# A change to a kernel

A Trainium2 kernel in raw Bass. Each change is traced through the code before it is run; then its result is given, and at the end why.

## The inputs

From the reference program:

~~~python
D_MODEL = 1024
BATCH = 1
SEQ = 512
DEPTH = 2
MEM_LEN = 256
EPS = 1e-6
SSM_HEADS = 16
SSM_HEAD_DIM = 64
D_SSM = SSM_HEADS * SSM_HEAD_DIM
SSM_GROUPS = 4
SSM_STATE = 128
SSM_CONV = 4
SSM_CHUNK = 128
CONV_CH = D_SSM + 2 * SSM_GROUPS * SSM_STATE
MLA_HEADS = 16
QK_NOPE = 64
QK_ROPE = 32
V_DIM = 64
Q_LORA = 384
KV_LORA = 256
D_ATTN = MLA_HEADS * V_DIM
ROPE_THETA = 10000.0
Q_BLOCK = 128
D_MIX = D_SSM + D_ATTN
_O1 = D_SSM
_O2 = _O1 + CONV_CH
_O3 = _O2 + SSM_HEADS
_O4 = _O3 + Q_LORA
_O5 = _O4 + KV_LORA
D_IN = _O5 + QK_ROPE
IN_SPLITS = (_O1, _O2, _O3, _O4, _O5)
MEM_HEADS = 4
MEM_HEAD_DIM = D_MODEL // MEM_HEADS
D_FF = 2816
FFN_CONV = 3
CTX_LEN = 256
GRID_W = 64
N_MIXERS = 3
HEAD_DIM = 64
N_HEADS = D_MODEL // HEAD_DIM
N_KV_HEADS = max(1, N_HEADS // 4)
NA_WIN_H = 8
NA_WIN_W = 16
NA_QCOLS = 16
NA_KCOLS = NA_QCOLS + NA_WIN_W
SWA_RADIUS = 128
D_FF_2 = ((8 * D_MODEL // 3 + 127) // 128) * 128
CONV_W = 3
RMS_EPS = 1e-6
NEG_INF = -1e30
def setup_inputs(seed=0):
    out = dict(first_inputs(seed))
    for name, value in second_inputs(seed + 1).items():
        if name != "x":
            out[name + "_2"] = value
    return out
def setup_inputs(seed=0):
    import zlib
    import numpy as np
    out = dict(_drawn_inputs(seed))
    spreads = {}
    factors = {'ssm_norm': 3.758,
     'q_norm': 4.401,
     'attn_out_norm': 3.351,
     'norm_mem_q': 8.0,
     'norm_mem_kv': 8.0,
     'norm_ffn': 3.464,
     'ffn_conv_b': 3.363,
     'g_attn_2': 8.0,
     'g_ffn_2': 6.501,
     'na_g_q_2': 8.0,
     'na_g_k_2': 8.0,
     'na_rpb_2': 6.698,
     'swa_g_q_2': 8.0,
     'swa_g_k_2': 8.0,
     'swa_sink_2': 8.0,
     'ffn_conv_b_2': 6.983}
    for name, (base, spread) in spreads.items():
        noise = np.random.default_rng([zlib.crc32(name.encode()), seed]).standard_normal(out[name].shape)
        drawn = base * np.exp(spread * noise) if base else spread * noise
        out[name] = jnp.asarray(drawn.astype(out[name].dtype))
    for name, factor in factors.items():
        out[name] = (out[name] * factor).astype(out[name].dtype)
    return out
~~~

## The kernel

This version passes the check below. Parts that the changes do not touch are left out, as marked.

~~~python
from contextlib import ExitStack
import numpy as np
import concourse.bass as bass
from concourse import mybir
F32 = mybir.dt.float32
F32R = mybir.dt.float32r
I32 = mybir.dt.int32
ALU = mybir.AluOpType
ACT = mybir.ActivationFunctionType
AX = mybir.AxisListType
P = 128
SEQ, CTX, DM = 512, 256, 1024
LAYERS = 2
KD = DM // P
# ... lines 15 to 18 left out
XBC = (SSM_HEADS * SSM_DIM + 2 * GROUPS * STATE) // P
TAPS = 4
NOPE, ROPE, VD = 64, 32, 64
QL, KVL = 384 // P, 256 // P
# ... lines 23 to 25 left out
FF = 2816 // P
FTAPS = 3
HEADS, HD, KV_HEADS = 16, 64, 4
# ... lines 29 to 69 left out
    at, tile, split, chunk = {}, 0, 0, 0
# ... lines 71 to 79 left out
    at, n = {}, 0
    def add(name, k):
        nonlocal n
        at[name] = n
# ... lines 84 to 94 left out
CONST_NAMES = ["ident", "ones", "blocks", "causal", "anti", "lower", "rot"]
# ... lines 96 to 98 left out
N_CONST = SIN_AT + SEQ
MLA_SCALE = (NOPE + ROPE) ** -0.5
def build(nc, a_stream, a_x, a_mem, a_ctx, a_pos, a_cols, a_const, a_bias, a_mod, a_out):
    L, n_tiles = place_linears()
    COL, n_cols = columns()
    with ExitStack() as stack:
# ... lines 105 to 129 left out
        const = sb("const", [P, N_CONST])
# ... lines 131 to 143 left out
        sum_t = sb("sum_t", [P, 2 * QB])
        mixed_t = sb("mixed_t", [P, QB])
        pair_of_ones = sb("pair_of_ones", [P, KD, 2])
        root_t = sb("root_t", [P, QB])
        var_t = sb("var_t", [P, QB])
        inv_t = sb("inv_t", [P, 2, QB])
        decay_a = sb("decay_a", [16, 1])
        nsink = sb("nsink", [P, HEADS])
        h_parts, ctx_parts, hc_parts = rounded("h", [P, KD, SEQ]), rounded("ctx", [P, KD, CTX]), rounded("hc", [P, KD, CTX])
        quarters_parts, lines_parts = rounded("quarters", [P, 4, SEQ]), rounded("lines", [P, 5, SEQ])
        arena_parts, sq_parts, rstd_parts = rounded("arena", [P, ARENA]), rounded("sq", [P, 4, SEQ]), rounded("rstd", [P, SEQ])
        ps = stack.enter_context(nc.psum_tensor("ps", [P, 8, 512], F32))
        psf = ps[:, :, :].rearrange("p b n -> p (b n)")
        def cut(at, *shape, of=arena):
            n = int(np.prod(shape))
            assert at + n <= ARENA
            v = of[:, at:at + n]
            return v if len(shape) == 1 else v.rearrange(
                "p (" + " ".join("abc"[:len(shape)]) + ") -> p " + " ".join("abc"[:len(shape)]),
                **{k: s for k, s in zip("abc", shape)})
        def cut_parts(at, *shape):
            return cut(at, *shape, of=arena_parts)
        def K(name):
            return const[:, CONST_AT[name]:CONST_AT[name] + P]
        def col(key, i=0):
            return cols[:, bass.ds(COL[key] + i, 1)] if not isinstance(i, int) else cols[:, COL[key] + i:COL[key] + i + 1]
        ident, ones = K("ident"), K("ones")
        xbc = cut(0, XBC, SEQ)
        z = cut(8192, KD, SEQ)
        w_high, w_rest = cut_parts(18432, 2, TILE), cut_parts(20480, 2, TILE)
        small = cut(12288, SMALL, SEQ)
        qT = cut(15872, 4, SEQ)
        kT = cut(17920, 4, SEQ)
        vT = cut(19968, 2 * QB, V1)
        dt_raw = small[:, QL + KVL, :]
# ... lines 179 to 184 stand in the diff
        def row_of(k):
            return spare[k // 4][0:16, k % 4, :]
        cbm = spare[0]
        btok = hc[:, 0:6, :].rearrange("p a b -> p (a b)").rearrange("p (g c n) -> p g c n", g=GROUPS, c=3)
        ecs, mdec_of = sq, [cut(18432, 4, SEQ), conv]
        cs_h = [prob[:, 0, 0:512], prob[:, 1, 0:512], probT[:, 0, 0:512], probT[:, 1, 0:512]]
        mod_tile = [spare[0][:, 0:2, :], spare[0][:, 2:4, :], sq[:, 0:2, :], sq[:, 2:4, :]]
        mod_acc = [ps[:, 5 + v, :] for v in range(2)]
        mod_whole = [spare[1][:, v, :] for v in range(2)]
        m_in = cut(14336, KD, MEM)
        m_h, m_rest = cut_parts(16384, KD, MEM), cut_parts(12288, KD, MEM)
        m_q = cut(4096, KD, SEQ)
        m_k = cut(8192, KD, MEM)
        m_v = cut(10240, 2, DM)
        glu = cut(0, FF, SEQ)
        g_high = [quarters_parts[:, 2 * i:2 * i + 2, :] for i in range(2)]
        g_rest = [cut_parts(15360 + 1024 * i, 2, SEQ) for i in range(2)]
        def chunks_at(at):
            return [cut_parts(at + k * SEQ, SEQ) for k in range(KD)]
        last512 = cut_parts(ARENA - SEQ, SEQ)
        rest_mix = [quarters_parts[:, k, :] for k in range(4)] + chunks_at(15872)[:4]
        rest_mq, rest_ffn, rest_ssm = chunks_at(0), chunks_at(FF * SEQ), chunks_at(4096)
        o_high, oc_high, z_high = cut_parts(0, KD, SEQ), cut_parts(16384, KD, CTX), cut_parts(8192, KD, SEQ)
        rest_na = [quarters_parts[:, k, :] for k in range(4)] + [lines_parts[:, k, :] for k in range(3)] + [last512]
        rest_na_ctx = [cut_parts(12288 + k * CTX, CTX) for k in range(KD)]
        rest_ctx = [lines_parts[:, k // 2, k % 2 * CTX:(k % 2 + 1) * CTX] for k in range(6)] + [last512[:, :CTX], last512[:, CTX:]]
        pre_up = chunks_at(4096), chunks_at(8192)[:6] + chunks_at(15360)[:2]
        pre_small = chunks_at(11264), [t[:, 2 * i:2 * i + 2, :].rearrange("p a b -> p (a b)") for t in (ctx_parts, hc_parts) for i in range(4)]
        q2 = cut(0, KD, SEQ)
        k2 = cut(4096, KD, SEQ + CTX)
        v2 = cut(10240, 6, DM)
        v2_swa = cut(7168, 6, KV_HEADS * HD)
        qc2 = cut(16384, KD, CTX)
        v2_shifted = nc.alloc_sbuf_tensor_at("v2_shifted", [P, 3, DM], F32, offset=place["rstd"])
        na_prob = [quarters[:, 2 * s:2 * s + 2, :].rearrange("p a b -> p (a b)") for s in range(2)]
        na_probT = [cut(20480 + 1024 * s, 1024) for s in range(2)]
        swa_prob = [cut(8704 + 1024 * s, 1024) for s in range(2)]
        swa_probT = [cut(11264 + 1024 * s, 1024) for s in range(3)]
        bias_of = [t[:, :, :].rearrange("p a b -> p (a b)").rearrange("p (a b k) -> p a b k", a=2, b=QB) for t in (sq, conv)]
        S = {}
        for name in ("mem_in", "pos_in", "cols_in", "const_in", "tables_in", "ctx_in", "stored", "tile_used", "lin_free",
                     "sq_ready", "sq_added", "norm_mm", "mixed", "squared_gain", "final_done", "turned_sum", "spread", "var_ready", "std_ready", "newton", "rstd_ready", "normed", "modded",
                     "conv_base", "conv_tap", "xbc_ready", "silu_ready", "glu_ready",
                     "h_half", "h_ready", "raw_half", "raw_used", "tile_half", "half_ready", "rest_ready", "gh_ready", "g_ready", "ang", "trig", "rope_done", "kpe_mul", "kpe_ready", "q_proj", "q_evac", "k_evac", "v_evac", "o_evac",
                     "mla_inv", "mla_pn", "sc_done", "biased", "max_raw", "nm_ready", "p_done", "ri_ready", "pn_done", "pt_done",
                     "pt_ready", "pv_done", "dt_a", "dt_d", "tcol", "xs_t", "xd_evac", "xd2_ready", "b_t", "b_evac", "cb_done",
                     "cb_evac", "csb_done", "ecs_ready", "t_ready", "e_ready", "m_ready", "st_done", "prev_step",
# ... lines 232 to 238 stand in the diff
        mod_landed = [sem(f"mod_landed{i}") for i in range(MOD_TILES)]
        x_in = [sem(f"x_in{k}") for k in range(KD)]
        def wait(eng, name, value):
            if not isinstance(value, int) or value > 0:
                eng.wait_ge(S[name] if isinstance(name, str) else name, value)
        def repeat(eng, count, body, tail=False, head=1):
            for i in range(head if count > 2 else 1):
                body(i)
            if count == 2:
                body(1)
            elif count > 2:
                with eng.Fori(head, count - tail) as i:
                    body(i)
                if tail:
                    body(count - 1)
        norms = []
        class Norm:
            def __init__(self, n_chunks, width, features, exact=False, bank=4, pooled=False, tail=1, halves=True, turned=None, columns=1, slots=conv):
                self.i = len(norms)
                self.n, self.w, self.features, self.exact, self.bank = n_chunks, width, features, exact, bank
                self.columns, self.slots = columns, slots
                self.squares = 0 if not columns else n_chunks - 1 if pooled else n_chunks
                self.adds = n_chunks if pooled else max(0, n_chunks - tail - 1) if columns else 0
                self.tail = 0 if pooled else tail
                self.sums = 1 + self.tail if columns else 0
                self.halves = halves
                self.turned = turned
                self.turned0 = sum(m.turned is not None for m in norms)
                self.counted = columns < 2
                self.normed0 = sum(m.n * m.counted for m in norms)
                self.half0 = sum(m.n for m in norms if m.halves)
                self.sq0 = sum(m.squares for m in norms)
                self.add0 = sum(m.adds for m in norms)
                self.mm0 = sum(m.sums for m in norms)
# ... lines 273 to 291 left out
        def pre_high_act(act, pre, ready, chunks):
            for k in chunks:
                for name, value in ready(k):
                    wait(act, name, value)
                act.activation(pre.high[k], x[:, k, :], ACT.Identity, scale=pre.gain_of(k)).then_inc(S["pre_high"], 1)
        def pre_rest_dve(dve, pre, chunks):
            for k in chunks:
                dve.wait_ge(S["pre_high"], pre.at + k + 1)
                dve.scalar_tensor_tensor(out=pre.rest[k], in0=x[:, k, :], scalar=pre.gain_of(k), in1=pre.high[k].bitcast(F32),
                                         op0=ALU.mult, op1=ALU.subtract).then_inc(S["pre_rest"], 1)
        def pre_scale_dve(dve, pre, lin, nm, to, name):
            dve.tensor_copy(rstd[:, :], nm.rows()).then_inc(S["pre_rows"], 1)
            dve.wait_ge(S["pre_rows"], pre.at // KD + 1)
# ... lines 305 to 329 left out
        def norm_pe(pe, nm, only=None):
# ... lines 331 to 348 left out
        def keep_busy(pe, bank, n):
            for _ in range(n):
                pe.matmul(ps[:, bank, 0:256], ident, const[:, 0:256], start=True, stop=True)
        def spread_pe(pe, nm, busy=None):
# ... lines 353 to 355 left out
            for t in range(nm.w // P):
                mm = pe.matmul(ps[:, nm.turned, t * P:(t + 1) * P], nm.stats()[3][:, t:t + 1].to_broadcast([P, P]), ident, start=True, stop=True)
# ... lines 358 to 360 left out
        def root_act(act, nm):
# ... lines 362 to 367 left out
            act.activation(root, total, ACT.Sqrt, bias=col("eps"), scale=1.0 / nm.features).then_inc(S["std_ready"], 1)
            if nm.exact:
                act.activation(half_var, total, ACT.Identity, bias=col("half_eps"), scale=-0.5 / nm.features)\
# ... lines 371 to 410 left out
        def split_dve(dve, nm, src, gain_of, high, rest, shift=None, moved=None, chunks=None, before=None, inverse=True):
# ... lines 412 to 414 left out
            def scale(k):
# ... lines 416 to 418 left out
            def leave(k):
                dve.wait_ge(S["half_ready"], nm.half0 + k + 1)
                to, top = rest(k), high(k).bitcast(F32)
                if moved:
                    ins = dve.tensor_tensor(to, moved(k), top, ALU.subtract)
                elif shift:
                    ins = dve.scalar_tensor_tensor(out=to, in0=slot(nm, k), scalar=shift(k), in1=top, op0=ALU.add,
                                                   op1=ALU.subtract)
                else:
                    ins = dve.tensor_tensor(to, slot(nm, k), top, ALU.subtract)
                ins.then_inc(S["rest_ready"], 1)
            for k in chunks:
                if before:
                    before(k)
                scale(k)
# ... lines 434 to 437 left out
        def high_act(act, nm, high, shift=None, moved=None, chunks=None):
            for k in chunks or range(nm.n):
# ... lines 440 to 447 left out
                else:
                    act.activation(to, of_, ACT.Copy).then_inc(S["half_ready"], 1)
# ... lines 450 to 466 left out
        def high_first(act, lin, i, c):
# ... lines 468 to 472 left out
            act.activation(side_of(lin, i, c, 0, w_high[:, t % 2, :]), side_of(lin, i, c, 0, ring[:, t % RING, :]), ACT.Copy)\
               .then_inc(S["h_half"], 1)
        def high_second(act, lin, i, c):
# ... lines 476 to 479 left out
            act.activation(side_of(lin, i, c, 1, w_high[:, t % 2, :]), side_of(lin, i, c, 1, ring[:, t % RING, :]), ACT.Copy)\
# ... lines 481 to 484 left out
        def rest(eng, lin, i, c):
# ... lines 486 to 491 left out
            eng.tensor_tensor(side_of(lin, i, c, 0, to), side_of(lin, i, c, 0, raw), side_of(lin, i, c, 0, top), ALU.subtract)\
# ... lines 493 to 495 left out
            eng.tensor_tensor(side_of(lin, i, c, 1, to), side_of(lin, i, c, 1, raw), side_of(lin, i, c, 1, top), ALU.subtract)\
# ... lines 497 to 513 left out
        def highs(act, lin, then={}):
# ... lines 515 to 550 left out
        def unscaled_pe(pe, lin, pre, between, after):
            for n, (m, k0) in enumerate([(0, 0), (1, 0), (0, 4), (1, 4)]):
# ... lines 553 to 558 left out
                for k in range(k0, k0 + 4):
                    block = slice(k * P, (k + 1) * P)
                    pe.wait_ge(S["pre_rest"], pre.at + k + 1)
# ... lines 562 to 675 left out
        def rows_act(act, lin, n_tok, width, dst, then={}, bank=0):
            per = KD * width // TILE
            for t in range(lin.tiles):
# ... lines 679 to 681 left out
                if t % per == per - 1:
                    act.wait_ge(S["tile_used"], lin.split0 + t + 1)
                    at = bank + t // per * n_tok
                    act.activation(dst(t // per), ps[:, at:at + n_tok, :width], ACT.Copy).then_inc(S["lin_free"], 1)
# ... lines 686 to 700 left out
        def att_pe(pe, A, p, half, par, first, last, fill={}):
# ... lines 702 to 710 left out
            def turn(un, u0, n):
# ... lines 712 to 716 left out
                for b in range(un["w"] // P):
                    at = A.turned[n % 2] + b * P
                    mm = pe.transpose(psf[:, at:at + P], A.prob[:, n % 2, b * P:(b + 1) * P], ident)
# ... lines 720 to 751 left out
        def att_dve(dve, A, p, half, par, first, last, then={}):
# ... lines 753 to 781 left out
        def att_act(act, A, p, half, par, first, last, then={}):
# ... lines 783 to 792 left out
            def copy(un, u0, n):
                act.wait_ge(S["pt_done"], u0 + (n + 1))
                wait(act, "pv_done", u0 + (n - 1))
                act.activation(A.probT[:, n % 2, 0:un["w"]], psf[:, A.turned[n % 2]:A.turned[n % 2] + un["w"]], ACT.Copy)\
# ... lines 797 to 836 left out
        lat_spaces = pairs_of(ctx_parts) + [sq_parts[:, k, :] for k in range(4)] + [cut_parts(21504 + k * SEQ, SEQ) for k in range(2)]
        lat_high, lat_rest = lat_spaces[:QL + KVL], lat_spaces[QL + KVL:]
        mw_space = hc_parts[:, 0:6, :].rearrange("p a b -> p (a b)")
        SECTIONS = [(0, QL * P), (QL * P, 2 * QL * P), (2 * QL * P, (2 * QL + KVL) * P)]
        mw_high = [mw_space[:, 0:QL * P], mw_space[:, 2 * QL * P:3 * QL * P], rstd_parts[:, 0:KVL * P]]
        mw_rest = [mw_space[:, QL * P:2 * QL * P], mw_space[:, 3 * QL * P:4 * QL * P], rstd_parts[:, KVL * P:2 * KVL * P]]
        def mw_count(l, p, section, n=2):
            return (l * (PAIRS - FIRST_SPLIT) + p - FIRST_SPLIT) * n + section + 1
        def lat_high_act(act, l, k):
            if k == 0:
                act.wait_ge(S["normed"], N[l]["kv"].done)
                act.wait_ge(S["dt_d"], 15 * (l + 1))
            act.activation(lat_high[k], small[:, k, :], ACT.Copy).then_inc(S["lat_high"], 1)
        def mw_high_act(act, l, p, section):
# ... lines 851 to 853 left out
            if p > FIRST_SPLIT:
                if section < 2:
                    act.wait_ge(S["q_proj"], 2 * (l * PAIRS + p - 1) + section + 1)
                else:
                    act.wait_ge(S["k_proj"], l * (PAIRS - FIRST_SPLIT) + p - FIRST_SPLIT)
            act.activation(mw_high[section], ring[:, t % RING, slice(*SECTIONS[section])], ACT.Copy).then_inc(S["mw_high"], 1)
        def mla_rests_pool(pool, l, p):
            t = L["mla", l].tile0 + 2 * p
            for section in range(len(SECTIONS)):
                pool.wait_ge(S["mw_high"], mw_count(l, p, section, len(SECTIONS)))
                if section == 2:
                    pool.wait_ge(S["raw_used"], t)
                pool.tensor_tensor(mw_rest[section], ring[:, t % RING, slice(*SECTIONS[section])], mw_high[section].bitcast(F32), ALU.subtract)                    .then_inc(S["raw_used" if section == 2 else "mw_rest"], 1)
        def mla_units(l):
            return [MlaUnit(l, p, n) for p in range(PAIRS) for n in range(MLA_UNITS)]
        def mla_project(pe, l, p, par):
# ... lines 870 to 875 left out
            def queries(a):
                wait(pe, "v_evac" if a else "k_evac", i)
                if p >= FIRST_SPLIT:
                    pe.wait_ge(S["lat_rest"], (l + 1) * (QL + KVL))
                    pe.wait_ge(S["mw_rest"], mw_count(l, p, a))
                    for k in range(QL):
                        block = slice(k * P, (k + 1) * P)
                        mm = three(pe, ps[:, a, :], mw_high[a][:, block], mw_rest[a][:, block], lat_high[k], lat_rest[k], k == 0, k == QL - 1)
# ... lines 884 to 890 left out
            def keys():
                pe.wait_ge(S["q_evac"], 2 * i + 1)
                if p >= FIRST_SPLIT:
                    pe.wait_ge(S["raw_used"], lin.tile0 + 2 * p + 1)
                    for k in range(KVL):
                        block = slice(k * P, (k + 1) * P)
                        mm = three(pe, ps[:, 0, :], mw_high[2][:, block], mw_rest[2][:, block], lat_high[QL + k], lat_rest[QL + k], k == 0, k == KVL - 1)
                    mm.then_inc(S["k_proj"], 1)
# ... lines 899 to 913 left out
        def mla_pe(pe, l):
# ... lines 915 to 922 left out
            pe.wait_ge(S["dt_d"], 15 * (l + 1))
# ... lines 924 to 930 left out
            def turn(un):
# ... lines 932 to 934 left out
                for kb in range(un.b + 1):
                    kk = slice(kb * P, (kb + 1) * P)
                    mm = pe.transpose(un.turned[:, kk], un.prob[:, kk], ident)
# ... lines 938 to 1013 left out
        def mla_act(act, l):
            units = mla_units(l)
            lin = L["mla", l]
            def evac_k(p):
                par = p % 2
                if p >= FIRST_SPLIT:
                    act.wait_ge(S["k_proj"], l * (PAIRS - FIRST_SPLIT) + p - FIRST_SPLIT + 1)
                else:
                    act.wait_ge(S["raw_used"], lin.tile0 + p * 2 + 1)
                act.activation(kT[0:64, 2 * par, :], ps[0:64, 0, :], ACT.Copy)
                act.activation(kT[0:64, 2 * par + 1, :], ps[64:P, 0, :], ACT.Copy).then_inc(S["k_evac"], 1)
            def evac_v(p):
# ... lines 1026 to 1029 left out
                act.activation(vT[:, par * QB:(par + 1) * QB, :].rearrange("p b (t d) -> p b t d", t=3)[:, :, 0:3:2, :],
                               ps[:, 1, :].rearrange("p (b a d) -> p b a d", b=QB, a=2), ACT.Copy).then_inc(S["v_evac"], 1)
# ... lines 1032 to 1036 left out
            def copy(un):
# ... lines 1038 to 1040 left out
                act.activation(un.probT, un.turned, ACT.Copy).then_inc(S["pt_ready"], 1)
# ... lines 1042 to 1058 left out
        def mla_squares_pool(pool, nm, l):
# ... lines 1060 to 1069 left out
            for k in range(QL + KVL):
                pool.wait_ge(S["lat_high"], l * (QL + KVL) + k + 1)
                pool.tensor_tensor(lat_rest[k], small[:, k, :], lat_high[k].bitcast(F32), ALU.subtract).then_inc(S["lat_rest"], 1)
# ... lines 1073 to 1076 left out
        posi = cut(8192, SEQ).bitcast(I32)
        def rope_tmp(rows_of):
            return [cut(8704 + n * SEQ, SEQ)[rows_of, :] for n in range(4)]
        def rope_dve(dve):
# ... lines 1081 to 1092 left out
            chain(dve.tensor_scalar(turns, turns, 12582912.0, None, ALU.subtract))
# ... lines 1094 to 1117 left out
        r16 = slice(0, 16)
        def dt_act(act, l):
            a0, d0 = 9 * l, 15 * l
            def exponent():
                act.activation(row_of(0), dt_raw[r16, :], ACT.Identity, bias=cols[r16, COL["dt_bias", l]:COL["dt_bias", l] + 1])\
                   .then_inc(S["dt_a"], 1)
                act.wait_ge(S["dt_a"], a0 + 1)
                act.activation(row_of(1), row_of(0), ACT.Abs).then_inc(S["dt_a"], 1)
                act.wait_ge(S["dt_a"], a0 + 2)
                act.activation(row_of(2), row_of(1), ACT.Exp, scale=-1.0).then_inc(S["dt_a"], 1)
                act.activation(decay_a[:, :], cols[r16, COL["a_log", l]:COL["a_log", l] + 1], ACT.Exp).then_inc(S["dt_a"], 1)
            def log():
                act.wait_ge(S["dt_d"], d0 + 1)
                act.activation(row_of(4), row_of(3), ACT.Ln).then_inc(S["dt_a"], 1)
            def ends():
                act.wait_ge(S["dt_d"], d0 + 14)
                for c in range(QB):
                    end = c * P + P - 1
                    act.activation(row_of(1)[:, c * P:(c + 1) * P], row_of(7)[:, c * P:(c + 1) * P], ACT.Exp, scale=-1.0,
                                   bias=row_of(7)[:, end:end + 1]).then_inc(S["dt_a"], 1)
            return exponent, log, ends
        def dt_dve(dve, l):
            a0, d0 = 9 * l, 15 * l
            def after(k, ins_of):
                wait(dve, "dt_d", d0 + k)
                ins_of().then_inc(S["dt_d"], 1)
            R = row_of
            dve.wait_ge(S["dt_a"], a0 + 3)
            after(0, lambda: dve.tensor_scalar(R(3), R(2), 1.0, None, ALU.add))
            after(1, lambda: dve.tensor_scalar(R(5), R(3), 1.0, None, ALU.subtract))
# ... lines 1148 to 1156 left out
            for c in range(QB):
                cc = slice(c * P, (c + 1) * P)
                after(10, lambda: dve.tensor_tensor_scan(row_of(7)[:, cc], ones[r16, :], row_of(2)[:, cc], 0.0, ALU.mult, ALU.add))
            dve.wait_ge(S["tcol"], l + 1)
            dve.tensor_copy(tcols[:, :, :], ps[:, 4, 0:192].rearrange("p (k n) -> p k n", k=3)).then_inc(S["dt_d"], 1)
        def dt_pe(pe, l):
            pe.wait_ge(S["dt_a"], 9 * (l + 1))
            for kind, row in enumerate((0, 7, 1)):
                for c in range(QB):
                    at = (kind * QB + c) * 16
                    mm = pe.transpose(ps[:, 4, at:at + 16], row_of(row)[:, c * P:(c + 1) * P], ident[r16, 0:16])
            mm.then_inc(S["tcol"], 1)
        def tcol(kind, c, h0, hn):
            return tcols[:, kind, :].rearrange("p (c h) -> p c h", h=16)[:, c, h0:h0 + hn]
        CC = slice(0, QB)
        def ssd_pe(pe, l):
            pe.wait_ge(S["xbc_ready"], XBC * (l + 1))
            for j in range(KD):
                if j >= 2:
                    pe.wait_ge(S["xd_evac"], l * KD + j - 1)
                for c in range(QB):
                    mm = pe.transpose(ps[:, j % 2, c * P:(c + 1) * P], xbc[:, j, c * P:(c + 1) * P], ident)
                mm.then_inc(S["xs_t"], 1)
            pe.wait_ge(S["o_evac"], MLA_HEADS * (l + 1))
            for g in range(GROUPS):
                if g >= 2:
                    pe.wait_ge(S["b_evac"], l * GROUPS + g - 1)
                for c in range(QB - 1):
                    mm = pe.transpose(ps[:, 2 + g % 2, c * P:(c + 1) * P], xbc[:, KD + g, c * P:(c + 1) * P], ident)
                mm.then_inc(S["b_t"], 1)
            for g in range(GROUPS):
                if g >= 2:
                    pe.wait_ge(S["cb_evac"], l * GROUPS + g - 1)
                for c in range(QB):
                    cc = slice(c * P, (c + 1) * P)
                    mm = pe.matmul(ps[:, 4 + g % 2, cc], xbc[:, KD + g, cc], xbc[:, KD + GROUPS + g, cc], start=True, stop=True)
                mm.then_inc(S["cb_done"], 1)
            def decays(g, heads):
                for r in heads:
                    if g > 0:
                        at = l * SSM_HEADS + (g - 1) * PER_GROUP + r + 1
# ... lines 1198 to 1204 stand in the diff
                if g > 0:
                    pe.wait_ge(S["prev_step"], 5 * (l * GROUPS + g))
                for c in range(QB - 1):
                    mm = pe.matmul(ps[:, 4 + c // 2, c % 2 * 256:c % 2 * 256 + 256], btok[:, g, c, :], xd2[:, c, :], start=True, stop=True)
                mm.then_inc(S["st_done"], 1)
            def outputs(g, q):
                prevs, j = prevs_of[g % 2], 2 * g + q
                heads = [(half, 2 * q + half, g * PER_GROUP + 2 * q + half) for half in range(2)]
                if g > 0:
                    pe.wait_ge(S["y_evac"], l * KD + j - 1)
                pe.wait_ge(S["skip_ready"], l * KD + j + 1)
                for half in range(2):
                    pe.matmul(ps[heads_of(half), 6 + q, :], skip[:, j % 4, half * 64:half * 64 + 64], xbc[:, j, :], start=True, stop=False)
                pe.wait_ge(S["prev_step"], 5 * (l * GROUPS + g + 1))
                pe.wait_ge(S["m_ready"], l * SSM_HEADS + heads[1][2] + 1)
                pe.wait_ge(S["cs_ready"], l * SSM_HEADS + heads[1][2] + 1)
                for c in range(QB):
                    cc = slice(c * P, (c + 1) * P)
                    for half, r, hd in heads:
                        mm = pe.matmul(ps[heads_of(half), 6 + q, cc], xd[:, c, hd * 64:hd * 64 + 64], mdec_of[g % 2][:, r, cc], start=False, stop=False)
                    for half, r, hd in heads if c else ():
                        mm = pe.matmul(ps[heads_of(half), 6 + q, cc], prevs[:, c - 1, r * 64:r * 64 + 64], cs_h[r][:, cc],
                                       start=False, stop=c == QB - 1)
                mm.then_inc(S["y_done"], 1)
# ... lines 1229 to 1234 stand in the diff
            for g in range(GROUPS):
                if g + 1 < GROUPS:
                    decays(g + 1, range(PER_GROUP))
                outputs(g, 0)
# ... lines 1239 to 1245 stand in the diff
                   .then_inc(S["b_evac"], 1)
            root_act(act, N[l]["attn"])
            for g in range(GROUPS):
                at = l * SSM_HEADS + g * PER_GROUP
                if g > 0:
                    act.wait_ge(S["prev_step"], 5 * (l * GROUPS + g))
                for r in range(PER_GROUP):
                    act.wait_ge(S["csb_done"], at + r + 1)
                    if g > 0:
                        act.wait_ge(S["cs_ready"], at - PER_GROUP + r + 1)
                    act.activation(ecs[:, r, :], ps[:, r, :], ACT.Exp).then_inc(S["ecs_ready"], 1)
                for q in range(2):
                    if g > 1:
                        act.wait_ge(S["y_done"], l * KD + 2 * (g - 2) + q + 1)
                    for r in (2 * q, 2 * q + 1):
                        for c in range(QB):
                            cc = slice(c * P, (c + 1) * P)
                            ins = act.activation(mdec_of[g % 2][:, r, cc], ps[:, r, cc], ACT.Relu, bias=tcol(1, c, g * PER_GROUP + r, 1), scale=-1.0)
                        ins.then_inc(S["t_ready"], 1)
                    for r in (2 * q, 2 * q + 1):
                        act.wait_ge(S["t_ready"], at + r + 1)
                        act.activation(mdec_of[g % 2][:, r, :], mdec_of[g % 2][:, r, :], ACT.Exp, scale=-1.0).then_inc(S["e_ready"], 1)
                if g > 0:
                    attention_highs(act, l, g - 1)
            first_high(act, L["out", l])
            attention_highs(act, l, GROUPS - 1)
        def attention_highs(act, l, g):
            for k in (2 * g, 2 * g + 1):
                act.wait_ge(S["y_evac"], l * KD + k + 1)
                o_high_act(act, O_OUT[l] + k, "normed", N[l]["attn"].normed0 + k + 1, o_high[:, k, :], h[:, k, :])
        def ssd_dve(dve, l):
            def diagonal(j):
                if j >= 4:
                    dve.wait_ge(S["y_done"], l * KD + j - 3)
                dve.tensor_scalar(skip[:, j % 4, :], ident, col(("dskip", l), j), None, ALU.mult).then_inc(S["skip_ready"], 1)
            def previous(g):
# ... lines 1282 to 1285 left out
                for c in (1, 2):
                    dve.wait_ge(S["prev_step"], p0 + 2 * c - 1)
                    end = c * P + P - 1
                    dve.tensor_tensor(prevs[:, c, :].rearrange("p (r d) -> p r d", r=4), prevs[:, c - 1, :].rearrange("p (r d) -> p r d", r=4),
                                      ecs[:, :, end:end + 1].to_broadcast([P, 4, 64]), ALU.mult).then_inc(S["prev_step"], 1)
# ... lines 1291 to 1296 left out
            dve.wait_ge(S["dt_d"], 15 * (l + 1))
            for j in range(KD):
                dve.wait_ge(S["xs_t"], l * KD + j + 1)
                dve.tensor_tensor(xd[:, :, j * P:(j + 1) * P].rearrange("p c (h d) -> p c h d", h=2),
                                  ps[:, j % 2, :].rearrange("p (c h d) -> p c h d", c=QB, h=2),
                                  tcol(0, CC, 2 * j, 2).unsqueeze(3).to_broadcast([P, QB, 2, 64]), ALU.mult).then_inc(S["xd_evac"], 1)
            for g in range(GROUPS):
                dve.wait_ge(S["cb_done"], l * GROUPS + g + 1)
                dve.tensor_tensor(cbm[:, g, :].rearrange("p (c n) -> p c n", c=QB), ps[:, 4 + g % 2, :].rearrange("p (c n) -> p c n", c=QB),
                                  K("lower").unsqueeze(1).to_broadcast([P, QB, P]), ALU.mult).then_inc(S["cb_evac"], 1)
            for g in range(GROUPS):
                at = l * SSM_HEADS + g * PER_GROUP
                if g == 0:
                    inverse_dve(dve, N[l]["attn"])
                if g == 0:
                    diagonal(0)
                    diagonal(1)
                    previous(0)
                for q in range(2):
                    for r in (2 * q, 2 * q + 1):
                        dve.wait_ge(S["e_ready"], at + r + 1)
                        dve.tensor_tensor(mdec_of[g % 2][:, r, :], mdec_of[g % 2][:, r, :], cbm[:, g, :], ALU.mult).then_inc(S["m_ready"], 1)
                    j = 2 * g + q
                    if g + 1 < GROUPS:
                        diagonal(j + 2)
                    scale_dve(dve, N[l]["attn"], of(h), lambda k: col(("attn_norm", l), k), of(h), chunks=(j,))
                if g > 0:
                    rests_of(2 * g - 2, 2 * g - 1)
                for q in range(2):
                    j = 2 * g + q
                    if q and g + 1 < GROUPS:
                        previous(g + 1)
                    dve.wait_ge(S["y_done"], l * KD + j + 1)
                    dve.tensor_tensor(z[:, j, :], z[:, j, :], ps[:, 6 + q, :], ALU.mult).then_inc(S["y_evac"], 1)
                if g == GROUPS - 1:
                    rests_of(KD - 2, KD - 1)
        def ssd_pool(pool, l):
            def weighted(g):
                pool.wait_ge(S["xd_evac"], l * KD + 2 * g + 2)
                if g > 0:
                    pool.wait_ge(S["st_done"], l * GROUPS + g)
                for c in range(QB - 1):
                    ins = pool.tensor_tensor(xd2[:, c, :].rearrange("p (h d) -> p h d", h=4),
# ... lines 1340 to 1345 stand in the diff
                for r in range(PER_GROUP):
                    if g > 0:
                        pool.wait_ge(S["y_done"], l * KD + 2 * (g - 1) + r // 2 + 1)
                    pool.wait_ge(S["ecs_ready"], at + r + 1)
                    pool.tensor_tensor(cs_h[r], xbc[:, KD + GROUPS + g, :], ecs[:, r, :], ALU.mult).then_inc(S["cs_ready"], 1)
                    if r == 1 and g + 1 < GROUPS:
                        weighted(g + 1)
        def xbc_act(act, l):
            def op(i, j, m):
                if not (isinstance(i, int) and i == 0):
                    act.wait_ge(S["xbc_ready"], l * XBC + i * 4 + (j - 3))
                act.activation(conv[:, j, :], ps[:, j, :], ACT.Identity, bias=col(("conv_b", l), m),
                               scale=col(("conv_w", l), m + (TAPS - 1) * XBC)).then_inc(S["conv_base"], 1)
                act.wait_ge(S["lin_free"], L["xbc", l].chunk0 + m + 1)
                act.activation(xbc[:, m, :], conv[:, j, :], ACT.Silu).then_inc(S["xbc_ready"], 1)
            linear_each(act, L["xbc", l], op, high)
        CB_FIRST = [l * (XBC + 2 * FF) for l in range(LAYERS)]
        CB_UP = [CB_FIRST[l] + XBC for l in range(LAYERS)]
        CB_UP2 = [LAYERS * (XBC + 2 * FF), LAYERS * (XBC + 2 * FF) + 4 * FF]
        CB_UPC = LAYERS * (XBC + 2 * FF) + 2 * FF
        TAPS_AT = {}
        at = 0
        for l in range(LAYERS):
            TAPS_AT["xbc", l] = at
            at += (TAPS - 2) * XBC
            TAPS_AT["up", l] = at
            at += (FTAPS - 2) * 2 * FF
        for key in (("up2", 0), ("upc", 0), ("up2", 1)):
            TAPS_AT[key] = at
            at += (FTAPS - 2) * 2 * FF
        def taps_dve(dve, lin, base0, taps0, width, taps, then=None, half=None, head=1):
            inner = len(taps) - 1
            def op(i, j, m):
                dve.wait_ge(S["conv_base"], base0 + m + 1)
                for n, (w, shift) in enumerate(taps):
# ... lines 1381 to 1392 left out
        def up_act(act, lin, key_w, key_b, base_tap, pair0, width, down, then=None, head=1, pre=None):
            def op(i, j, m):
                if pre and isinstance(i, int) and i == 0 and j < 2:
                    act.wait_ge(S["pre_scaled"], pre.scaled + j + 1)
                if not (isinstance(i, int) and i == 0):
                    act.wait_ge(S["glu_ready"], pair0 + i * 2 + (j // 2 - 1))
                act.activation(conv[:, j, :width], ps[:, j, :width], ACT.Identity, bias=col(key_b, m),
                               scale=col(key_w, m + base_tap * 2 * FF)).then_inc(S["conv_base"], 1)
# ... lines 1401 to 1439 left out
        D_AT, at = {}, 0
# ... lines 1441 to 1472 left out
        def g_high_act(act, key, pair0, width, n):
            if n < L[key].tiles:
# ... lines 1475 to 1478 left out
                act.activation(g_high[t][:, :, :width], glu[:, 2 * pair:2 * pair + 2, :width], ACT.Copy).then_inc(S["gh_ready"], 1)
        def split_input(eng, key, width, n):
            if n < L[key].tiles:
                pair, t = n % PAIRS_G, (L[key].tile0 + n) % 2
                eng.wait_ge(S["gh_ready"], D_AT[key] + n + 1)
                eng.tensor_tensor(g_rest[t][:, :, :width], glu[:, 2 * pair:2 * pair + 2, :width],
                                  g_high[t][:, :, :width].bitcast(F32), ALU.subtract).then_inc(S["g_ready"], 1)
        def down_act(act, key, pair0, width, then={}):
# ... lines 1487 to 1516 left out
        def down_pool(pool, key, then={}, inputs=None):
# ... lines 1518 to 1569 left out
        def mod_add_dve(dve, l, g):
# ... lines 1571 to 1576 left out
            dve.tensor_tensor(to, ps[:, 7, 0:8].rearrange("p (q v) -> p q v", v=2), bias.unsqueeze(2).to_broadcast([P, 4, 2]), ALU.add)\
               .then_inc(S["mod_ready"], 1)
        def mod_gain_dve(dve, l):
            dve.wait_ge(S["mod_ready"], MOD_GROUPS * (l + 1))
            for w, (key, sc) in enumerate((("g_attn", SC1), ("g_ffn", SC2))):
                g = cols[:, COL[key, l]:COL[key, l] + KD].unsqueeze(2).to_broadcast([P, KD, 2])
# ... lines 1583 to 1615 left out
        def copy_act(act, lin, to, width, func=ACT.Copy, scale=1.0, then={}, skip=0):
            def op(i, j, m):
# ... lines 1618 to 1621 left out
                act.activation(to(m), ps[:, j, :width], func, scale=scale).then_inc(S["lin_free"], 1)
# ... lines 1623 to 1626 left out
        def o_high_act(act, at, evac, value, to, of_):
            act.wait_ge(S[evac], value)
            act.activation(to, of_, ACT.Copy).then_inc(S["o_high"], 1)
        def o_rest_dve(dve, at, top, to, of_):
            dve.wait_ge(S["o_high"], at + 1)
            dve.tensor_tensor(to, of_, top.bitcast(F32), ALU.subtract).then_inc(S["o_rest"], 1)
# ... lines 1633 to 1659 left out
        def out_residual_dve(dve, l, to, then={}):
# ... lines 1661 to 1668 left out
        def mem_pass(l):
            def units(p, half, par):
                out = []
                for hd in range(MEM_HEADS):
                    for b in range(QB):
                        qs = slice(b * P, (b + 1) * P)
                        out.append(dict(
                            w=MEM, keys=[(0, MEM)], add=[], pn=l * MEM_UNITS + hd * QB + b + 1,
                            qk=[(m_q[:, 2 * hd + c, qs], lambda lo, hi, c=c, hd=hd: m_k[:, 2 * hd + c, lo:hi]) for c in range(2)],
                            o_free=[("mo_evac", l * MEM_HEADS + hd - 1)] if hd >= 2 else [],
                            out=[(ps[:, 2 * (hd % 2) + c, qs],
                                  lambda kb, hd=hd, c=c: m_v[:, kb, hd * 256 + c * P:hd * 256 + (c + 1) * P]) for c in range(2)]))
                return out
            return Pass(MEM_UNITS, U_MEM[l], units)
        def mem_dve(dve, l):
            def out(hd):
                at = 2 * (hd % 2)
                dve.wait_ge(S["mo_high"], l * MEM_HEADS + hd + 1)
                dve.tensor_tensor(h_parts[:, 2 * hd:2 * hd + 2, :], ps[:, at:at + 2, :], o_high[:, 2 * hd:2 * hd + 2, :].bitcast(F32),
                                  ALU.subtract).then_inc(S["mo_evac"], 1)
            att_dve(dve, mem_pass(l), 0, 0, 0, True, True, {QB * hd + 7: lambda hd=hd: out(hd) for hd in range(MEM_HEADS - 1)})
            out(MEM_HEADS - 1)
        def mem_act(act, l):
            def out(hd):
                act.wait_ge(S["pv_done"], U_MEM[l] + (hd + 1) * QB)
                at = 2 * (hd % 2)
                act.activation(o_high[:, 2 * hd:2 * hd + 2, :], ps[:, at:at + 2, :], ACT.Copy).then_inc(S["mo_high"], 1)
            att_act(act, mem_pass(l), 0, 0, 0, True, True, {QB * hd + 6: lambda hd=hd: out(hd) for hd in range(MEM_HEADS - 1)})
# ... lines 1697 to 1716 left out
        QK_AT, at = {}, 0
# ... lines 1718 to 1733 left out
        def qk_act(act, key, width, scaled, behind_first=None):
            q0 = QK_AT[key]
            scale, bias = (1.0, "hd_eps") if scaled else (1.0 / HD, "eps")
            def op(i, j, m):
# ... lines 1738 to 1743 left out
                act.activation(root_of[j % 2][:, :width], ps[:, 4 + j % 2, :width], ACT.Sqrt, bias=col(bias), scale=scale).then_inc(S["qstd_ready"], 1)
# ... lines 1745 to 1747 left out
        def qk_dve(dve, key, width, dst, gain_of, then=None, half=None):
# ... lines 1749 to 1763 left out
        class Duo:
# ... lines 1765 to 1780 left out
            def cut(self, tiles, n):
                un = self.units[n]
                return tiles[n % len(tiles)][:, 0:un.step * len(un.heads)].rearrange("p (a k) -> p a k", a=len(un.heads))[:, :, 0:un.w]
# ... lines 1784 to 1791 left out
        def duo_pe(pe, D):
# ... lines 1793 to 1801 left out
            def turn(n):
# ... lines 1803 to 1805 left out
                for i in range(len(un.heads)):
                    for b in range(un.w // P):
                        mm = pe.transpose(D.turned(n)[:, i, b * P:(b + 1) * P], D.cut(D.prob, n)[:, i, b * P:(b + 1) * P], ident)
                mm.then_inc(S["pt_done"], 1)
            def values(n):
# ... lines 1811 to 1816 left out
                for a in range(2):
                    mm = pe.matmul(psf[heads_of(a), INVERSE:INVERSE + P], inv2[:, v % 2, a:a + 1].to_broadcast([P, HD]), ident,
# ... lines 1819 to 1823 left out
                for b in range(block.w // P):
                    for a in range(2):
                        pT = D.cut(D.probT, n)[:, a, :] if block.w <= 512 else D.cut(D.probT, n - 1 + a)[:, 0, :]
# ... lines 1827 to 1844 left out
        def duo_exps_act(act, D, n):
# ... lines 1846 to 1849 left out
            for i, a in enumerate(un.heads):
                ins = act.activation(D.cut(D.prob, n)[:, i, :], D.scores(n)[:, i, :], ACT.Exp, bias=top2[:, un.block % 2, a:a + 1],
                                     accum_out=sum2[:, un.block % 2, a:a + 1])
            ins.then_inc(S["p_done"], 1)
        def duo_copy_act(act, D, n):
# ... lines 1855 to 1857 left out
            act.activation(D.cut(D.probT, n), D.turned(n), ACT.Copy).then_inc(S["pt_ready"], 1)
# ... lines 1859 to 1966 left out
        def rope2_dve(dve, m):
            dve.wait_ge(S["rot_mm"], m + 1)
            wait(dve, "roped", m - 3)
            dve.tensor_tensor(conv[:, m % 4, :], ps[:, 6 + m % 2, :], const[:, SIN_AT:SIN_AT + SEQ], ALU.mult).then_inc(S["rot_sin"], 1)
# ... lines 1971 to 1973 left out
        def rope2_pool(pool, m):
            pool.wait_ge(S["rot_mm"], m + 1)
            pool.tensor_tensor(rope2_chunk(m), rope2_chunk(m), const[:, COS_AT:COS_AT + SEQ], ALU.mult).then_inc(S["rot_cos"], 1)
# ... lines 1977 to 2000 left out
        def swa_dve(dve):
            added = [0]
            def top(n):
# ... lines 2004 to 2006 left out
                for lo, hi, mask in un.of.add:
                    part = SWA.scores(n)[:, :, lo:hi]
                    dve.tensor_tensor(part, part, mask.unsqueeze(1).to_broadcast([P, len(un.heads), P]), ALU.add).then_inc(S["biased"], 1)
# ... lines 2010 to 2217 left out
        def _(dve):
            for l in range(LAYERS):
# ... lines 2220 to 2245 left out
                pre_scale_dve(dve, PRE["up", l], L["up", l], n["ffn"], lambda j: ps[:, j, :], "pre_scaled")
# ... lines 2247 to 2267 left out
            dve.tensor_scalar(nsink[:, :], cols[:, COL["sink"]:COL["sink"] + HEADS], -1.0, None, ALU.mult).then_inc(S["nsink_ready"], 1)
# ... lines 2269 to 2308 left out
        def _(act):
            act.dma_start(const[:, 0:2 * P], a_const[:, 0:2 * P]).then_inc(S["const_in"], 16)
# ... lines 2311 to 2313 left out
            act.dma_start(posi[:, :], a_pos.to_broadcast([P, SEQ])).then_inc(S["pos_in"], 16)
            def down_squares(nm, src, lin, at=12):
                return {at + k: lambda k=k: squares_act(act, nm, src, freed(lin), [k]) for k in range(4)}
            for l in range(LAYERS):
# ... lines 2318 to 2371 left out
                copy_act(act, L["mq", l], lambda m: m_q[:, m, :], SEQ, ACT.Copy, (DM // MEM_HEADS) ** -0.5)
# ... lines 2373 to 2460 left out
        def _(pool):
# ... lines 2462 to 2472 left out
            pool.dma_start(const[:, 2 * P:], a_const[:, 2 * P:]).then_inc(S["tables_in"], 16)
# ... lines 2474 to 2546 left out
        for at in (64, 96):
# ... lines 2548 to 2594 left out
    at, n = columns()
# ... lines 2596 to 2628 left out
def pack_constants():
# ... lines 2630 to 2633 left out
    put("ident", i == j)
# ... lines 2635 to 2688 left out
~~~

## The check

Each version is built for the chip and then run in the instruction-level simulator with its race detector on. The run must end, and the outputs must be finite and agree with the reference within bounds. A version can fail by a data race, a semaphore race, a deadlock, NaN or inf, wrong values, a read of memory that it has not written, or a refusal by the build. The simulator fills memory that was never written with NaN and refuses most reads of bytes that still belong to an earlier tile.

## Change 1, to the kernel above

~~~diff
--- before.py
+++ after.py
@@ -179,6 +179,8 @@
         xd = cut(12288, QB, 1024)
         prevs_of = [cut(20480, 3, 256), cut(16384, 3, 256)]
         skip = cut(17920, 4, P)
+        row_parts, row_pick = cut_parts(21504, SEQ)[0:80, :], cut_parts(22016, 16)[0:80, :]
+        row_left, row_mid = cut(20480, SEQ)[0:16, :], cut_parts(20992, SEQ)[0:16, :]
         xd2 = cut(17152, 3, 256)
         tcols = cut(22528, 3, 4 * 16)
         spare = [t[:, :, :].rearrange("p a b -> p (a b)").rearrange("p (g n) -> p g n", n=SEQ) for t in (ctx, hc)]
@@ -232,7 +234,7 @@
                      "cs_ready", "y_done", "y_evac", "cond_ready", "mod_step", "mod_summed",
                      "mod_ready", "gain_ready", "qsq_ready", "qsq_mm", "qstd_ready", "qrstd_ready", "rot_mm",
                      "rot_cos", "rot_sin", "roped", "shifted", "inv_spread", "inv_row", "sink_exp", "sum_ready", "mo_evac", "na_evac", "swa_evac", "o_high", "o_rest", "mo_high",
-                     "k_proj", "lat_high", "lat_rest", "mw_high", "mw_rest", "pre_high", "pre_rest", "pre_rows", "pre_scaled", "skip_ready", "nsink_ready"):
+                     "k_proj", "lat_high", "lat_rest", "mw_high", "mw_rest", "pre_high", "pre_rest", "pre_rows", "pre_scaled", "skip_ready", "row_parts", "nsink_ready"):
             S[name] = sem(name)
         landed = [sem(f"landed{i}") for i in range(RING)]
         bias_in = [sem(f"bias_in{i}") for i in range(2)]
@@ -1198,7 +1200,7 @@
                         pe.wait_ge(S["ecs_ready"], at)
                         pe.wait_ge(S["t_ready"], at)
                     hd = g * PER_GROUP + r
-                    pe.matmul(ps[:, r, :], ident[r16, hd:hd + 1].to_broadcast([16, P]), row_of(7), start=True,
+                    pe.matmul(ps[:, r, :], row_pick[:, hd:hd + 1].to_broadcast([80, P]), row_parts, start=True,
                               stop=True).then_inc(S["csb_done"], 1)
             def states(g):
                 pe.wait_ge(S["xd2_ready"], l * GROUPS + g + 1)
@@ -1229,6 +1231,7 @@
             norm_pe(pe, N[l]["attn"])
             pe.wait_ge(S["xd_evac"], KD * (l + 1))
             pe.wait_ge(S["b_evac"], GROUPS * (l + 1))
+            pe.wait_ge(S["row_parts"], ROW_STEPS * (l + 1))
             decays(0, range(PER_GROUP))
             pe.wait_ge(S["cb_evac"], GROUPS * (l + 1))
             states(0)
@@ -1239,7 +1242,29 @@
                 if g + 1 < GROUPS:
                     states(g + 1)
                 outputs(g, 1)
+        ROW_STEPS = 9
+        def rows_act_parts(act, l):
+            r0 = ROW_STEPS * l
+            act.wait_ge(S["dt_d"], 15 * (l + 1))
+            act.wait_ge(S["xs_t"], l * KD + 1)
+            act.activation(row_parts, const[0:80, 0:SEQ], ACT.Copy, scale=0.0).then_inc(S["row_parts"], 1)
+            act.activation(row_pick, const[0:80, 0:16], ACT.Copy, scale=0.0).then_inc(S["row_parts"], 1)
+            act.wait_ge(S["row_parts"], r0 + 2)
+            act.activation(row_parts[0:16, :], row_of(7), ACT.Copy).then_inc(S["row_parts"], 1)
+            for at in (0, 32, 64):
+                act.activation(row_pick[at:at + 16, :], ident[at:at + 16, at:at + 16], ACT.Copy).then_inc(S["row_parts"], 1)
+            act.wait_ge(S["row_parts"], r0 + 7)
+            act.activation(row_mid, row_left, ACT.Copy)
+            act.activation(row_parts[32:48, :], row_left, ACT.Copy).then_inc(S["row_parts"], 1)
+        def rows_pool_parts(pool, l):
+            r0 = ROW_STEPS * l
+            pool.wait_ge(S["row_parts"], r0 + 6)
+            pool.tensor_tensor(row_left, row_of(7), row_parts[0:16, :].bitcast(F32), ALU.subtract).then_inc(S["row_parts"], 1)
+            pool.wait_ge(S["row_parts"], r0 + 8)
+            pool.tensor_tensor(row_parts[64:80, :], row_left, row_mid.bitcast(F32), ALU.subtract).then_inc(S["row_parts"], 1)
+            pool.wait_ge(S["row_parts"], r0 + 9)
         def ssd_act(act, l):
+            rows_act_parts(act, l)
             for g in range(GROUPS):
                 act.wait_ge(S["b_t"], l * GROUPS + g + 1)
                 act.activation(btok[:, g, :, :], ps[:, 2 + g % 2, 0:384].rearrange("p (c n) -> p c n", c=3), ACT.Copy)\
@@ -1340,6 +1365,7 @@
                                              xd[:, c, g * 256:(g + 1) * 256].rearrange("p (h d) -> p h d", h=4),
                                              tcol(2, c, 4 * g, 4).unsqueeze(2).to_broadcast([P, 4, 64]), ALU.mult)
                 ins.then_inc(S["xd2_ready"], 1)
+            rows_pool_parts(pool, l)
             weighted(0)
             for g in range(GROUPS):
                 at = l * SSM_HEADS + g * PER_GROUP
~~~

### Trace

1. Hunks in order.
   - Hunk 1 adds arena views: `row_parts` (F32R, columns 21504..22016, rows 0..79), `row_pick` (F32R, 22016..22032), `row_left` (F32, 20480..20992, rows 0..15), `row_mid` (F32R, 20992..21504).
   - Hunk 2 adds the semaphore `row_parts`.
   - Hunk 3 changes the `decays` matmul operands, with output still `ps[:, r, :]`, banks 0..3.
   - Hunk 4 adds a PE wait of `ROW_STEPS * (l + 1)`.
   - Hunk 5 adds `rows_act_parts`, `rows_pool_parts` and the ACT call.
   - Hunk 6 adds the Pool call before `weighted(0)`.

2. Arithmetic of the new product. The old one selected row hd of `row_of(7)` with a broadcast identity column. The new one contracts 80 rows. `row_pick` rows 0..15, 32..47 and 64..79 each get `ident[at:at + 16, at:at + 16]`, a 16x16 identity, because a diagonal block starts at (at, at). The other rows, 16..31 and 48..63, stay 0 from the scale=0.0 copies, in both operands. For hd=0, 5 and 15 the column picks rows hd, 32+hd and 64+hd. Their contents are rounded(x), rounded(x-high) and (x-high)-mid. Rounding the same `row_left` gives the same value in `row_mid` and rows 32..47. The sum recovers x to about fp32, since the last piece is tiny. Values are sound.

3. Do the zero fills yield zeros? Source `const[0:80, 0:512]` covers ident, ones, blocks and causal. Finite times 0 is 0 or -0. The causal entries are packed in left-out lines; an infinite mask would give NaN, but the mask is added to scores and nothing printed suggests infinity. `copy_act` already passes a scale with `ACT.Copy`, so the scale applies. Columns from 256 on come from a Pool DMA (`tables_in`), whose wait on ACT's side is not printed. By this point the MLA masks have been used and ACT consumed their results, so the landing precedes through that chain.

4. Semaphore run, l=0. ACT: row fill 1, pick fill 2, wait 2, high copy 3, three pick copies 4, 5, 6. Pool waits 6 and subtracts, giving 7. ACT waits 7, writes `row_mid` without an increment, and its copy to rows 32..47 gives 8. Pool waits 8, writes rows 64..79, giving 9. PE waits 9. For l=1, r0=9: ACT waits 11 and 16, Pool waits 15, 17 and 18, PE waits 18. Each value has one possible set of increments, since ACT and Pool alternate strictly. Layer 1's ACT increments come after ACT waited `csb_done` in layer 0, which follows the 9.

5. `row_mid` has no increment of its own. Can Pool read it early? The increment to 8 sits on the next ACT instruction. The Trainium skill's PSUM page calls the ScalarE queue strict FIFO and says an engine-attached increment fires on that instruction's completion. `evac_k` carries the same shape, one increment behind two activations. In-order completion of the two is the assumption here, a modest one.

6. Same-engine dependencies. The high copy overwrites part of the fill: ACT waits r0+2. The picks do likewise. Pool's second subtraction reads `row_left` from its first; the GPSIMD page warns that consecutive Pool instructions are no barrier between cores. The wait at 8 follows 7, the first one's completion, so that hazard is ordered. Pool reads `row_of(7)` after ACT's wait on `dt_d` 15*(l+1), passed on through count 6.

7. Does `row_of(7)` survive MLA? It is `spare[1]`, chunk 3: hc flat columns 1536..2048. `mw_space` and `btok` stop at 1536. Its new readers end before 9, hence before `csb_done`, where the old reader stood. Nothing that waited for the old reader becomes too early.

8. Earlier owners of 20480..22032. `vT` starts at 19968, and with V1 = 192 (from the t=3 rearrange with 64 columns) runs to 21504. Two of the `lat_spaces` take 21504..22528. Both are read by PE in MLA. ACT waits `xs_t` at l*KD+1, whose transposes must sit after MLA on PE, because `xd` at 12288 overlays `small` and `qT` and is filled on `xs_t`. The TensorE page has matmuls finishing in program order, so all those reads are over. Pool's write to `row_left` follows ACT through count 6. `w_rest` (from 20480) was consumed by PE even earlier.

9. Is `prevs_of[0]`, 20480..21248, written while Pool still uses `row_left` or `row_mid`? `previous(0)` consumes the state sums of `states(0)`; its opening lines are left out, but it must await `st_done`, as it reads that PSUM. `states(0)` is issued after PE's wait for 9, and 9 is the completion of Pool's last read. That overlap is ordered.

10. Later owners of `row_parts`. It is read by decays for g=0..3. `tcols` starts at 22528, above 22032; `mdec_of[0]` ends at 20480; `skip` ends at 18432. The next user is `w_rest` for the out linear. `first_high` stands on ACT after the g=3 waits on `csb_done` 16, and a rest follows its high. All 16 decays matmuls are done by then. Layer 1's rewrite lies far behind that.

11. Does anything lock up? ACT at ssd start waits `dt_d`, already required by `mla_pe`, and `xs_t` 1, which needs only `xbc_ready`. Then it waits 7 from Pool, which needs only ACT's 6. Pool needs ACT's 8. PE emits `b_t` for g=0,1 without ACT, and stops at g=2 for `b_evac`, which ACT reaches after 8. DVE's `xd_evac` does not need ACT. What Pool does just before `ssd_pool` is not printed; it would have to wait on `b_evac` or a later ACT event to close a cycle.

12. Operand rules. Both matmul operands are F32R, start at partition 0 and span 80 rows; N=512 fits one bank. Every byte of `row_parts` and `row_pick` is written through the rounding view. Pool's inputs both start at partition 0 and its output at 64, with no PSUM operand. The skill does not say whether a Pool output may start at partitions other than its inputs'; ACT shifts partitions already in `evac_k`. A stride-0 F32R stationary is new too, the printed broadcasts being F32; no stated rule forbids it. Arena bounds: 22032 is below the end of `tcols`, so `cut` accepts it.

13. Weighing: no fault follows from the printed lines. The riskiest access is Pool's `row_left` and `row_mid` inside `prevs_of[0]`, closed by `pe.wait_ge(S["row_parts"], ROW_STEPS * (l + 1))` ahead of `states(0)`. Remaining doubt lies in the build's view of the shifted Pool output and broadcast F32R weights. The forecast is a pass.

Verdict before the run: it passes the check (chance of passing: 79 in 100).

### Result

The version passed the check.

## Why change 1 passed

A near version failed with a data race:

~~~text
RaceCondition: Serialization hazard (Pool instruction with Q7 core 0 writing SBUF partitions 64-79 then Pool instruction with Q7 core 4 writing SBUF partitions 64-79): the earlier instruction is Pool instruction #109 and engine Pool is only synchronized with Pool instructions through #108 when the current instruction issues; two Q7 cores both reading, or both writing, the same 16 SBUF partitions at the same time can corrupt data and hang the Pool engine (seen on trn2 hardware). Make the Pool engine wait for the earlier instruction's completion before it issues the current one.
Earlier instruction:
[cut]
~~~

From that version to this one:

~~~diff
--- before.py
+++ after.py
@@ -1263,4 +1263,5 @@
             pool.wait_ge(S["row_parts"], r0 + 8)
             pool.tensor_tensor(row_parts[64:80, :], row_left, row_mid.bitcast(F32), ALU.subtract).then_inc(S["row_parts"], 1)
+            pool.wait_ge(S["row_parts"], r0 + 9)
         def ssd_act(act, l):
             rows_act_parts(act, l)
~~~

The most fragile spot is Pool's second subtraction, which writes `row_parts[64:80, :]`. By the settled rule, cores are counted from the operand's start partition, so core 0 writes partitions 64-79 there. The next Pool compute is, likely, the first `pool.tensor_tensor(xd2[:, c, :]...` of `weighted(0)`. It starts at partition 0, so core 4 writes 64-79. The only printed wait ahead of it in `weighted(0)` is on `xd_evac`, a DVE count that says nothing about the subtraction.

The deciding line is `pool.wait_ge(S["row_parts"], r0 + 9)`, because 9 is the subtraction's own increment. The near version lacks exactly this line. Its message names a core 0 write and then a core 4 write on 64-79, with Pool synchronized only through #108 while the earlier instruction is #109. The later partner's text is cut, so that pairing is likely. The serialization rule comes from the message; the GPSIMD page separately says consecutive Pool instructions are no barrier between cores.

The two subtractions are themselves separated by the wait for `r0 + 8`, since 8 follows 7. PE's wait for `ROW_STEPS * (l + 1)` orders the matmul reads but does nothing for Pool.

On a chip. No chip run of this version is shown, and a pass in the simulator leaves that open.

The trace in hindsight. The forecast was right, but its reasons miss the deciding risk. Step 6 cites the core warning and closes only the pair of subtractions. Step 4 lists the l=1 wait for 18 without its purpose. Step 12 notes "its output at 64" but never asks which core writes there or what Pool issues next. Step 13 therefore ranks the `prevs_of[0]` overlap highest.

The pass settles, for the build and simulator only, the shifted Pool output, the broadcast F32R weights of step 12, and step 5's `row_mid` without its own increment. Steps 3, 8, 9, 10 and 11 rested partly on left-out lines: the table landing and mask values, the order after MLA, the opening of `previous(0)`, the later arena user, and Pool's preceding work.

To carry over. When a change adds a Pool compute instruction whose output starts at a partition other than 0, count its cores from that start. Then check that Pool waits for its completion before the next Pool instruction that writes the same 16 partitions through another core.
